# A change to a kernel

A Trainium2 kernel in Tile. Each change is traced through the code before it is run; then its result is given, and at the end why.

## The inputs

From the reference program:

~~~python
D_MODEL = 1024
BATCH = 1
SEQ = 512
DEPTH = 2
HEAD_DIM = 64
A_HEADS = 16
A_WIDTH = A_HEADS * HEAD_DIM
DILATED_PAIRS = ((128, 1), (512, 4), (2048, 16))
B_HEADS = D_MODEL // (2 * HEAD_DIM)
B_QK_WIDTH = 2 * B_HEADS * HEAD_DIM
B_V_DIM = 2 * HEAD_DIM
B_WIDTH = B_HEADS * B_V_DIM
IN_WIDTHS = (A_WIDTH, A_WIDTH, A_WIDTH, A_WIDTH,
             B_QK_WIDTH, B_QK_WIDTH, B_WIDTH, B_WIDTH,
             D_MODEL, D_MODEL)
IN_TOTAL = sum(IN_WIDTHS)
ROPE_THETA = 500000.0
ROPE_DIM = HEAD_DIM // 4
Q_BLOCK = 128
RMS_EPS = 1e-6
SUBLN_EPS = 1e-5
NEG = -1e30
kernel_name = 'hybrid_dilated_diff_gated_trunk'
_drawn_inputs = setup_inputs
def setup_inputs(seed: int = 0) -> dict:
    key = jax.random.key(seed)
    ks = jax.random.split(key, 16)
    f32 = jnp.float32
    x = jax.random.normal(ks[0], (BATCH, SEQ, D_MODEL), f32)
    norm_w = 1.0 + 0.02 * jax.random.normal(ks[1], (DEPTH, D_MODEL), f32)
    w_in = jax.random.normal(ks[2], (DEPTH, D_MODEL, IN_TOTAL), f32) * D_MODEL ** -0.5
    lambda_q1 = 0.1 * jax.random.normal(ks[3], (DEPTH, HEAD_DIM), f32)
    lambda_k1 = 0.1 * jax.random.normal(ks[4], (DEPTH, HEAD_DIM), f32)
    lambda_q2 = 0.1 * jax.random.normal(ks[5], (DEPTH, HEAD_DIM), f32)
    lambda_k2 = 0.1 * jax.random.normal(ks[6], (DEPTH, HEAD_DIM), f32)
    subln_w = 1.0 + 0.02 * jax.random.normal(ks[7], (DEPTH, B_V_DIM), f32)
    w_proj_a = jax.random.normal(ks[8], (DEPTH, A_WIDTH, D_MODEL), f32) * A_WIDTH ** -0.5
    w_proj_b = jax.random.normal(ks[9], (DEPTH, B_WIDTH, D_MODEL), f32) * B_WIDTH ** -0.5
    w_out = jax.random.normal(ks[10], (DEPTH, D_MODEL, D_MODEL), f32) * D_MODEL ** -0.5
    final_norm_w = 1.0 + 0.02 * jax.random.normal(ks[11], (D_MODEL,), f32)
    return {'x': x, 'norm_w': norm_w, 'w_in': w_in,
            'lambda_q1': lambda_q1, 'lambda_k1': lambda_k1,
            'lambda_q2': lambda_q2, 'lambda_k2': lambda_k2,
            'subln_w': subln_w, 'w_proj_a': w_proj_a, 'w_proj_b': w_proj_b,
            'w_out': w_out, 'final_norm_w': final_norm_w}
def setup_inputs(seed=0):
    import zlib
    import numpy as np
    out = dict(_drawn_inputs(seed))
    spreads = {}
    factors = {'norm_w': 3.663, 'subln_w': 8.0, 'final_norm_w': 2.828}
    for name, (base, spread) in spreads.items():
        noise = np.random.default_rng([zlib.crc32(name.encode()), seed]).standard_normal(out[name].shape)
        drawn = base * np.exp(spread * noise) if base else spread * noise
        out[name] = jnp.asarray(drawn.astype(out[name].dtype))
    for name, factor in factors.items():
        out[name] = (out[name] * factor).astype(out[name].dtype)
    return out
~~~

## The kernel

This version passes the check below. Parts that the changes do not touch are left out, as marked.

~~~python
import math
from contextlib import ExitStack
import numpy as np
import concourse.bass as bass
import concourse.tile as tile
from concourse import mybir
from concourse._compat import with_exitstack
F32 = mybir.dt.float32
F32R = mybir.dt.float32r
AF = mybir.ActivationFunctionType
OP = mybir.AluOpType
PSUM = bass.MemoryType.PSUM
DRAM = bass.MemoryType.DRAM
P = 128
T = 512
D = 1024
NB = 8
DEPTH = 2
HD = 64
SCALE = HD ** -0.5
BIG = 1e30
SWAP = [(i ^ 8) if i < 16 else i for i in range(32)]
def bits(ap):
    return ap.bitcast(F32)
@with_exitstack
def trunk_kernel(ctx: ExitStack, tc: tile.TileContext, x, xtok, ws, norm_w, subln_w, final_w, lams, negb, rope,
                 ident_in, out):
    nc = tc.nc
    fix = ctx.enter_context(tc.tile_pool(name="fix", bufs=1))
    blk = ctx.enter_context(tc.tile_pool(name="blk", bufs=32))
    wpool = ctx.enter_context(tc.tile_pool(name="wpool", bufs=3))
    att = ctx.enter_context(tc.tile_pool(name="att", bufs=2))
    tmp = ctx.enter_context(tc.tile_pool(name="tmp", bufs=10))
    small = ctx.enter_context(tc.tile_pool(name="small", bufs=4))
    psj = ctx.enter_context(tc.tile_pool(name="psj", bufs=3, space=PSUM))
    pss = ctx.enter_context(tc.tile_pool(name="pss", bufs=2, space=PSUM))
    pst = ctx.enter_context(tc.tile_pool(name="pst", bufs=2, space=PSUM))
    pso = ctx.enter_context(tc.tile_pool(name="pso", bufs=1, space=PSUM))
    dram = ctx.enter_context(tc.tile_pool(name="dram", bufs=1, space=DRAM))
    x1_dram = dram.tile([4, P, 2, T], F32, name="x1_dram")
    pa_dram = dram.tile([DEPTH, 4, P, D], F32, name="pa_dram")
    g_dram = dram.tile([DEPTH, 2, 4, P, D], F32, name="g_dram")
    v_dram = dram.tile([DEPTH, 2, 8, P, 4, P], F32, name="v_dram")
    yb_dram = dram.tile([DEPTH, 6, P, 2, T], F32, name="yb_dram")
    def b4(name):
        return blk.tile([P, 2, T], F32R, tag="b4", name=name)
    def f4(name):
        return blk.tile([P, 2, T], F32, tag="b4", name=name)
    def t2(name):
        return tmp.tile([P, T], F32, tag="t2", name=name)
    chunks, loads = plan()
    preps, need, first_prep, first_load = [], [], [], []
    n = 0
    for c, ch in enumerate(chunks):
        first_prep.append(len(preps))
        first_load.append(n)
        if ch[0] == "S":
            preps += [(c, i) for i in range(14)]
            need += [n + k for k in (3, 4, 4, 4, 5, 6, 6, 6)] + [n + 8] * 6
            n += 8
        else:
# ... lines 62 to 64 left out
            n += m
    raw, whi, wlo = {}, {}, {}
    n_load = [0]
    n_prep = [0]
    quarters = {}
    def load_to(i):
        while n_load[0] < min(i, len(loads)):
            j = n_load[0]
            if loads[j][0] == "add":
                n_load[0] += 1
                continue
            raw[j] = f4(f"raw{j}")
            to = raw[j].rearrange("p a t -> p (a t)")
            nc.sync.dma_start(to, ws[j])
            n_load[0] += 1
    def split(j, src):
        whi[j] = wpool.tile([P, 1024], F32R, tag="whi", name=f"whi{j}")
        wlo[j] = wpool.tile([P, 1024], F32R, tag="wlo", name=f"wlo{j}")
        nc.scalar.activation(whi[j], src, AF.Copy)
        nc.vector.tensor_tensor(wlo[j], src, bits(whi[j]), OP.subtract)
    def flat(t):
        return t.rearrange("p a t -> p (a t)")
    def sum_of(c, name, p, of, add):
        t = quarters[c, name, p] = f4(f"{name}_{c}{p}")
        nc.scalar.activation(flat(t), flat(of), AF.Copy, scale=-1.0)
        nc.gpsimd.dma_start(out=flat(t), in_=add, accum_op=OP.add)
    def stage_S(c, p):
        l0 = first_load[c]
        load_to(l0 + p + 1)
        quarters[c, "11", p] = raw.pop(l0 + p)
        sum_of(c, "T1", p, quarters[c, "11", p], ws[l0 + 6 + p])
    def prep_S(j, c, i):
        l0, q, p = first_load[c], quarters, i % 2
        if i < 2:
            q[c, "22", p] = raw.pop(l0 + 2 + p)
        elif i in (6, 7):
            q[c, "21", p] = raw.pop(l0 + 4 + p)
        name = ("11", "T1", "T2", "21", "T3", "22", "21")[i // 2]
        split(j, flat(q[c, name, p]))
        if i < 2:
            sum_of(c, "T3", p, q[c, "22", p], ws[l0 + 6 + p])
        elif i < 4:
            q[c, "T2", p] = f4(f"T2_{c}{p}")
            nc.vector.tensor_tensor(q[c, "T2", p], q[c, "T1", p], q[c, "22", p], OP.subtract)
        elif i in (8, 9):
            nc.vector.tensor_tensor(q[c, "21", p], q[c, "21", p], q[c, "T2", p], OP.add)
    def prep_to(i):
        while n_prep[0] <= min(i, len(preps) - 1):
            j = n_prep[0]
            c, k = preps[j]
# ... lines 115 to 117 left out
            else:
                split(j, flat(raw.pop(first_load[c] + k)))
            n_prep[0] += 1
            load_to(need[min(j + 3, len(need) - 1)])
            if j + 2 < len(preps):
                c, k = preps[j + 2]
                if chunks[c][0] == "S" and k < 2:
                    stage_S(c, k)
    chunk_no = [0]
    def next_chunk(what):
        c = chunk_no[0]
        chunk_no[0] += 1
        assert chunks[c][1] == what, (chunks[c], what)
        return c, first_prep[c]
    nw = fix.tile([P, DEPTH, NB], F32, name="nw")
    nc.sync.dma_start(nw, norm_w)
    ident = fix.tile([P, P], F32, name="ident")
    sw_in = fix.tile([P, DEPTH], F32, name="sw_in")
    nbt = fix.tile([P, 2, T], F32, name="nbt")
    ct = fix.tile([P, T], F32, name="ct")
    st = fix.tile([P, T], F32, name="st")
    rb = fix.tile([P, T], F32, name="rb")
    mhalf = fix.tile([P, 4], F32, name="mhalf")
    nc.vector.memset(mhalf, -0.5)
    pt0 = fix.tile([P, 2, 512], F32R, name="pt0")
    pt1 = fix.tile([P, 2, 640], F32R, name="pt1")
    pt2 = fix.tile([P, 2, 256], F32R, name="pt2")
    nc.gpsimd.memset(bits(pt1[:, :, 0:128]), 0.0)
    st_ = {"y": {}, "z": {}, "v": {}, "qk": {}}
    def h_block(layer, k, src):
        if k % 2 == 0 and (layer, k // 2) not in st_["hf"]:
            st_["hf"][layer, k // 2] = f4(f"hf{layer}{k // 2}")
        f = st_["hf"][layer, k // 2][:, k % 2]
        nc.scalar.activation(f, src, AF.Copy, scale=nw[:, layer, k:k + 1])
        h = b4(f"h{layer}_{k}")
        nc.vector.tensor_copy(h[:, 0], f)
        nc.vector.tensor_tensor(h[:, 1], f, bits(h[:, 0]), OP.subtract)
        st_["hnew"][k] = h
    LO, HI = slice(0, 256), slice(256, 512)
# ... lines 157 to 171 left out
    def h_split(layer, names):
        for name in names:
            for j in range(2):
                t = st_["sf"][name, j].rearrange("p k t -> p (k t)")
                s = b4(f"{name}_{layer}{j}")
                nc.scalar.activation(s[:, 0], t, AF.Copy)
                nc.vector.tensor_tensor(s[:, 1], t, bits(s[:, 0]), OP.subtract)
                st_["s"][name, j] = s
    def inv_sqrt(r, ps, scale, eps):
        nc.vector.tensor_scalar(r, ps[:, 0:4], scale, eps, OP.mult, OP.add)
        nc.gpsimd.tensor_tensor(r, r, mhalf, OP.pow)
    def square(layer, tb, c, src):
        if "ss" not in st_:
            st_["ss"] = small.tile([P, 2, 4], F32, tag="ssum", name=f"ss{layer}", bufs=2)
        ss = st_["ss"]
        scr = tmp.tile([P, T], F32, tag="t2", name=f"scr{layer}{tb}{c}")
        nc.scalar.activation(scr, src, AF.Square, accum_out=ss[:, c, tb:tb + 1])
    def rstd_cols():
        ss = st_.pop("ss")
        r = small.tile([P, 4], F32, tag="rstd", name="rstd", bufs=2)
        nc.vector.tensor_tensor(r, ss[:, 0], ss[:, 1], OP.add)
        inv_sqrt(r, r, 1.0 / D, 1e-6)
        st_["rcol"] = r
    def layer_tables():
        ps = pst.tile([P, T], F32, tag="t", name="ps_rb")
        for tb in range(4):
            nc.tensor.transpose(ps[:, tb * P:(tb + 1) * P], st_["rcol"][:, tb:tb + 1].to_broadcast([P, P]), ident)
        nc.scalar.activation(rb, ps, AF.Copy)
        nc.gpsimd.tensor_tensor(ct, rb, ct, OP.mult)
        nc.gpsimd.tensor_tensor(st, rb, st, OP.mult)
    def proj_T(what, rhs, evac, pool=None, tag="pj"):
        steps = []
        c, j0 = next_chunk(what)
        hold = {}
        def step(b, k):
            if b == 0 and k == 0:
                prep_to(j0 + 2)
            if k == 0:
                hold[b] = (pool or psj).tile([P, T], F32, tag=tag, name=f"pj{c}_{b}")
# ... lines 211 to 222 left out
        return steps
    def tok3(ps, hh, hl, wi, o, n, first, last):
        w_h, w_l = whi[wi][:, o:o + n], wlo[wi][:, o:o + n]
        nc.tensor.matmul(ps, hh, w_h, start=first, stop=False, skip_group_check=True)
        nc.tensor.matmul(ps, hh, w_l, start=False, stop=False, skip_group_check=True)
        nc.tensor.matmul(ps, hl, w_h, start=False, stop=last, skip_group_check=True)
    def proj_V(what, lhs, evac):
        steps = []
        c, j0 = next_chunk(what)
        hold = {}
        def step(tb, k):
            if tb == 0 and k == 0:
                prep_to(j0 + 2)
            if k == 0:
                hold[tb] = psj.tile([P, T], F32, tag="pj", name=f"pv{c}_{tb}")
            hb, t = lhs(k), slice(tb * P, tb * P + P)
            tok3(hold[tb][:, :256], hb[:, 0, t], hb[:, 1, t], j0 + k // 4, 256 * (k % 4), 256, k == 0, k == 7)
            if tb == 3 and k == 3:
                prep_to(j0 + 3)
            if k == 7:
                evac(tb, hold.pop(tb))
        for tb in range(4):
            for k in range(8):
                steps.append((360, lambda tb=tb, k=k: step(tb, k)))
        return steps
    ring = [0]
    def bank(name):
        ring[0] += 1
        pool, tag = (psj, "pj") if ring[0] % 5 < 3 else (pss, "s")
        return pool.tile([P, T], F32, tag=tag, name=name)
    def proj_W(what, lhs, evac):
        steps = []
        c, j0 = next_chunk(what)
        hold = {}
        def step(k, tb):
            if tb == 0 and k % 2 == 0:
                prep_to(j0 + k // 2 + 2)
            if k == 0:
                hold[tb] = bank(f"pw{c}_{tb}")
            hb, t = lhs(k), slice(tb * P, tb * P + P)
            tok3(hold[tb], hb[:, 0, t], hb[:, 1, t], j0 + k // 2, 512 * (k % 2), 512, k == 0, k == 7)
            if k == 7:
                evac(tb, hold.pop(tb))
# ... lines 266 to 269 left out
    def proj_S(what, evac, hook=None):
        steps = []
        c, j0 = next_chunk(what)
        X, Y, Z, cp = {}, {}, {}, {}
        def operand(i, kk, a):
            if i in (0, 3, 6):
                hb = st_["h"][kk + (0, 4)[i > 0]]
                o = 128 * a + (256 if i == 6 else 0)
            else:
                hb = st_["s"][{1: "S1", 2: "S2", 4: "S3", 5: "S4"}[i], kk // 2]
                o = 256 * (kk % 2) + 128 * a
            return hb[:, 0, o:o + P], hb[:, 1, o:o + P]
        def keep(name, ps, a):
            cp[name, a] = t2(f"{name}_{c}{a}")
            nc.scalar.activation(cp[name, a], ps, AF.Copy)
        def add(name, ps, a):
            t = cp.pop((name, a))
            nc.vector.tensor_tensor(t, ps, t, OP.add)
            return t
        def done(i, a):
            if i == 0:
                keep("c1", X[a], a)
            elif i == 1:
                keep("c5", Y[a], a)
            elif i == 2:
                keep("c2", X[a], a)
            elif i == 3:
                evac(a, 0, add("c1", Z.pop(a), a))
            elif i == 4:
                evac(2 + a, 1, add("c5", X[a], a))
            elif i == 5:
                evac(a, 1, add("c2", Y.pop(a), a))
            else:
                evac(2 + a, 0, X.pop(a))
        def step(i, kk, a):
            if a == 0 and kk % 2 == 0:
                prep_to(j0 + 2 * i + kk // 2 + 2)
            if kk == 0:
                if i == 0:
                    X[a] = pss.tile([P, T], F32, tag="s", name=f"X{c}_{a}")
                elif i == 1:
                    Y[a] = psj.tile([P, T], F32, tag="pj", name=f"Y{c}_{a}")
                elif i == 3:
                    Z[a] = pst.tile([P, T], F32, tag="t", name=f"Z{c}_{a}")
                if hook:
                    hook(i, a)
            ps = (X, Y, X, Z, X, Y, X)[i][a]
            hh, hl = operand(i, kk, a)
            tok3(ps, hh, hl, j0 + 2 * i + kk // 2, 512 * (kk % 2), 512, kk == 0 and i in (0, 1, 3),
                 kk == 3 and i in (3, 5, 6))
            if kk == 3:
                done(i, a)
        for i in range(7):
            for kk in range(4):
                for a in range(2):
                    steps.append((683, lambda i=i, kk=kk, a=a: step(i, kk, a)))
        return steps
    def hrhs(k):
        return st_["h"][k]
    def move(to, of):
        nc.sync.dma_start(bits(to), bits(of))
    def ev_qk(key):
        def f(b, ps):
            sw = t2(f"sw{key}{b}")
            nc.vector.stream_shuffle(sw, ps, SWAP)
            r = t2(f"rot{key}{b}")
            nc.vector.tensor_tensor(r, ps, ct, OP.mult)
            nc.gpsimd.tensor_tensor(sw, sw, st, OP.mult)
            nc.vector.tensor_tensor(r, r, sw, OP.add)
            hl = b4(f"hl{key}{b}")
            f_ = -SCALE if b == 0 else 1.0
            nc.scalar.activation(hl[:, 1], r, AF.Copy, scale=f_)
            nc.vector.scalar_tensor_tensor(hl[:, 0], r, f_, bits(hl[:, 1]), OP.mult, OP.subtract)
            if b == 0:
                qx = b4(f"qx{key}")
                for half in range(2):
                    mine = slice(64 * half, 64 * half + 64)
                    move(qx[0:64, half], hl[mine, 1])
                    move(qx[64:128, half], hl[mine, 0])
                st_["qk"][key] = [qx]
            else:
                for half in range(2):
                    kx = b4(f"kx{key}{half}")
                    mine = slice(64 * half, 64 * half + 64)
                    move(kx[0:64], hl[mine])
                    move(kx[64:128, 0], hl[mine, 1])
                    move(kx[64:128, 1], hl[mine, 0])
                    st_["qk"][key].append(kx)
        return f
    def ev_v(layer, br):
        def f(tb, half, src):
            v = t2(f"v{layer}{br}{tb}{half}") if (tb >= 2 and half == 0) else src
            nc.scalar.activation(v, src, AF.Copy, scale=st_["rcol"][:, tb:tb + 1])
            to = v_dram[layer, br, 4 * half:4 * half + 4, :, tb].rearrange("u p c -> p u c")
            nc.sync.dma_start(to, v.rearrange("p (u c) -> p u c", u=4))
        return f
    def load_v(key, store):
        store["vf"] = t2(f"vf{key}").rearrange("p (t c) -> p t c", t=4)
        nc.sync.dma_start(store["vf"], v_dram[key[0], key[1], key[2]])
    def split_v(key, store):
        n = 2 if key[1] == 0 else 1
        f = store["vf"].rearrange("p t (h d) -> p t h d", h=n)
        v = b4(f"vt{key}")
        vv = flat(v).rearrange("p (t h s d) -> p t h s d", t=4, h=n, s=2)
        nc.scalar.activation(vv[:, :, :, 0], f, AF.Copy)
        nc.vector.tensor_tensor(vv[:, :, :, 1], f, bits(vv[:, :, :, 0]), OP.subtract)
        store["v"] = flat(v).rearrange("p (t c) -> p t c", t=4)
    def ev_gate(layer, which):
        def f(tb, half, src):
            g = t2(f"g{layer}{which}{tb}{half}") if (tb >= 2 and half == 0) else src
            nc.scalar.activation(g, src, AF.Sigmoid, scale=st_["rcol"][:, tb:tb + 1])
            nc.sync.dma_start(g_dram[layer, which, tb, :, T * half:T * half + T], g)
        return f
    def ev_z(key):
        def f(b, ps):
            if b == 0:
                st_["z"][key] = att.tile([P, 2, T], F32, tag="z", name=f"z{key}")
            z = st_["z"][key]
            nc.vector.tensor_tensor(z[:, b], ps, rb, OP.mult)
            if b == 1:
                nc.scalar.activation(z, z, AF.Silu)
        return f
    def s_steps(key, half, br, store):
        qx, kx = st_["qk"][key][0], st_["qk"][key][1 + half]
        mn = small.tile([P, 4], F32, tag="mn", name=f"mn{key}{half}")
        den = small.tile([P, 4], F32, tag="den", name=f"den{key}{half}")
        pr = store["p", half] = []
        store["den", half] = den
        def s(i):
            n = (i + 1) * P
            ps = pss.tile([P, T], F32, tag="s", name=f"s{key}{half}{i}")
            q = qx[:, half, i * P:(i + 1) * P]
            if i == 1:
                p = att.tile([P, n], F32, tag="p1", bufs=3, name=f"p{key}{half}1")
            else:
                if i == 0:
                    store["pt", half] = f4(f"p{key}{half}").rearrange("p a t -> p (a t)")
                c = (896, 0, 512, 0)[i]
                p = store["pt", half][:, c:c + n]
            bias = nbt[:, br, 384 - 128 * i:512]
            if i == 0:
                nc.tensor.matmul(ps[:, :2 * P], q, kx[:, :, :P], start=True, stop=True)
                nc.vector.tensor_tensor(p, ps[:, :P], bias, OP.add)
                bias = p
                ps = ps[:, P:]
            else:
                nc.tensor.matmul(ps[:, :n], q, kx[:, 0, :n], start=True, stop=False)
                nc.tensor.matmul(ps[:, :n], q, kx[:, 1, :n], start=False, stop=True)
            nc.vector.tensor_tensor_reduce(p, ps[:, :n], bias, 1.0, 3e38, OP.add, OP.min, mn[:, i:i + 1])
            nc.scalar.activation(p, p, AF.Exp, bias=mn[:, i:i + 1], scale=-1.0, accum_out=den[:, i:i + 1])
            pr.append(p)
        return [(520, lambda i=i: s(i)) for i in range(4)]
    def t_steps(key, pr):
        def t(which):
            ps = pst.tile([P, T], F32, tag="t", name=f"t{key}{which}")
            if which == 0:
                todo = [(0, i, i * P) for i in range(4)]
                n, dst = 512, pt0[:, :, 0:512]
            elif which == 1:
                todo = [(3, 3, 0)] + [(1, i, i * P) for i in range(1, 4)]
                n, dst = 512, pt1[:, :, 128:640]
            else:
                todo = [(2, 2, 0), (2, 3, P)]
                n, dst = 256, pt2[:, :, 0:256]
            for j, i, c in todo:
                nc.tensor.transpose(ps[:, c:c + P], pr[i][:, j * P:(j + 1) * P], ident)
            nc.scalar.activation(dst[:, 0], ps[:, :n], AF.Copy)
            nc.vector.tensor_tensor(dst[:, 1], ps[:, :n], bits(dst[:, 0]), OP.subtract)
        return [(440, lambda w=w: t(w)) for w in range(3)]
    def pt_rhs(j, s):
        return [pt0[:, s, 0:512], pt1[:, s, 256:640], pt2[:, s, 0:256], pt1[:, s, 0:256]][j]
    def pt_block(j, i, s):
        t, c = ((pt0, i * P), (pt1, 256 + (i - 1) * P), (pt2, (i - 2) * P), (pt1, P))[j]
        return t[:, s, c:c + P]
    COL = [0, 128, 256, 256]
    def a_pair(layer, u):
        key = (layer, 0, u)
        store = {}
        def norm(half):
            r = small.tile([P, 4], F32, tag="r", name=f"r{key}{half}")
            nc.vector.reciprocal(r, store["den", half])
            for i in range(4):
                p = store["p", half][i]
                nc.scalar.activation(p, p, AF.Copy, scale=r[:, i:i + 1])
        def pv(half):
            o = pso.tile([P, T], F32, tag="o", name=f"o{key}{half}")
            for n, j in enumerate((0, 1, 3, 2)):
                v = store["v"][:, j, P * half:P * half + P]
                for s in range(2):
                    nc.tensor.matmul(o[:, COL[j]:], v, pt_rhs(j, s), start=(n == 0 and s == 0), stop=(n == 3 and s == 1))
            if half == 0:
                store["y"] = t2(f"y{key}")
                mine, other = slice(0, 64), slice(64, 128)
            else:
                mine, other = slice(64, 128), slice(0, 64)
            c = t2(f"c{key}{half}")
            nc.scalar.activation(c[mine], o[other], AF.Copy)
            nc.vector.tensor_tensor(store["y"][mine], o[mine], c[mine], OP.add)
        def fin():
            y = b4(f"ya{key}")
            st_["y"][layer, 0, u] = y
            f = store["y"]
            nc.vector.tensor_tensor(f, f, st_["z"][layer, 0, u // 2][:, u % 2], OP.mult)
            nc.scalar.activation(y[:, 0], f, AF.Copy)
            nc.vector.tensor_tensor(y[:, 1], f, bits(y[:, 0]), OP.subtract)
        def scores(half):
            ss = s_steps(key, half, 0, store)
            if half == 0:
                load_v(key, store)
            else:
                ss = [(0, lambda: split_v(key, store))] + ss
            w, f = ss[-1]
            ss[-1] = (w, lambda: (f(), norm(half)))
            return ss
        def values(half):
            vv = t_steps((key, half), store["p", half]) + [(1200, lambda: pv(half))]
            return vv + [(0, fin)] if half else vv
        return scores, values
    def b_head(layer, u):
        key = (layer, 1, u)
        store = {}
        def comb():
            r = small.tile([P, 4], F32, tag="rb0", name=f"rb{key}")
            q = small.tile([P, 4], F32, tag="rb1", name=f"rq{key}")
            nc.vector.reciprocal(q, store["den", 1])
            nc.vector.reciprocal(r, store["den", 0])
            nc.vector.scalar_tensor_tensor(q, q, nlam[:, layer:layer + 1], store["den", 0], OP.mult, OP.mult)
            store["r"] = r
            for i in range(4):
                p, p2 = store["p", 0][i], store["p", 1][i]
                nc.vector.scalar_tensor_tensor(p, p2, q[:, i:i + 1], p, OP.mult, OP.add)
        def pv(half):
            ps = pso.tile([P, T], F32, tag="o", name=f"o{key}{half}")
            for n in range(2):
                i = 2 * half + n
                for j in range(i + 1):
                    v = store["v"][:, j]
                    for s in range(2):
                        nc.tensor.matmul(ps[:, 256 * n:256 * n + 256], pt_block(j, i, s), v,
                                         start=(j == 0 and s == 0), stop=(j == i and s == 1))
            if half == 0:
                store["o"] = tmp.tile([P, 4, P], F32, tag="t2", name=f"of{key}")
                store["ss"] = small.tile([P, 4], F32, tag="rs", name=f"rs{key}")
            o = store["o"][:, 2 * half:2 * half + 2]
            pp = ps.rearrange("p (n s d) -> p n s d", n=2, s=2)
            nc.scalar.activation(o, pp[:, :, 0], AF.Copy)
            nc.vector.tensor_tensor(o, pp[:, :, 1], o, OP.add)
            for n in range(2):
                i = 2 * half + n
                r = store["r"][:, i:i + 1]
                scr = small.tile([P, P], F32, tag="sqs", name=f"sqs{key}{i}", bufs=2)
                nc.scalar.activation(scr, o[:, n], AF.Square, scale=r, accum_out=store["ss"][:, i:i + 1])
        def rms():
            r = store["ss"]
            inv_sqrt(r, r, 1.0 / P, 1e-5)
        def scale():
            r = store["ss"]
            nc.vector.tensor_tensor(r, r, store["r"], OP.mult)
            o = store["o"]
            nc.vector.tensor_tensor(o, o, r.unsqueeze(2).to_broadcast([P, 4, P]), OP.mult)
        def turn():
            ps = pst.tile([P, T], F32, tag="t", name=f"ot{key}")
            for tb in range(4):
                nc.tensor.transpose(ps[:, tb * P:(tb + 1) * P], store["o"][:, tb], ident)
            f = t2(f"yf{key}")
            z = st_["z"][layer, 1, u // 2][:, u % 2]
            nc.vector.scalar_tensor_tensor(f, ps, subw[:, layer:layer + 1], z, OP.mult, OP.mult)
            y = b4(f"yb{key}")
            st_["y"][layer, 1, u] = y
            nc.scalar.activation(y[:, 0], f, AF.Copy)
            nc.vector.tensor_tensor(y[:, 1], f, bits(y[:, 0]), OP.subtract)
            if u < 6:
                nc.sync.dma_start(yb_dram[layer, u], bits(y))
        def scores(half):
            ss = s_steps(key, half, 1, store)
            if half == 0:
                load_v(key, store)
            else:
                ss = [(0, lambda: split_v(key, store))] + ss
                w, f = ss[-1]
                ss[-1] = (w, lambda: (f(), comb()))
            return ss
        def values(half):
            if half == 0:
                return t_steps((key, 0), store["p", 0]) + [(900, lambda: pv(0)), (900, lambda: pv(1))]
            return [(0, rms), (0, scale), (0, lambda: None), (430, turn)]
        return scores, values
    def back(layer):
        for u in range(6):
            y = st_["y"][layer, 1, u] = b4(f"yr{layer}{u}")
            nc.sync.dma_start(bits(y), yb_dram[layer, u])
    def run(main, side=()):
        tot_m = sum(w for w, _ in main) or 1
        done, j = 0.0, 0
        n = len(side)
        for w, f in main:
            f()
            done += w
            while j < n and (j + 1) / (n + 1) <= done / tot_m:
                side[j][1]()
                j += 1
        while j < n:
            side[j][1]()
            j += 1
    def qk(layer, br, u):
        return lambda: proj_T((layer, "qk", br, u), hrhs, ev_qk((layer, br, u)))
    def zz(layer, br, s):
        return lambda: proj_T((layer, "z", br, s), hrhs, ev_z((layer, br, s)))
    def vs(layer, br):
        return lambda: proj_S((layer, "v", br), ev_v(layer, br))
    def gate(layer, which):
        return lambda: proj_S((layer, "gate", which), ev_gate(layer, which))
    pres = {}
    def pa(layer, i):
        c = slice(256 * i, 256 * i + 256)
        def pre():
            st_["pg", i] = f4(f"pg{layer}{i}").rearrange("p a (b c) -> p (a b) c", b=2)
            nc.sync.dma_start(st_["pg", i], g_dram[layer, 0, :, :, c].rearrange("t p c -> p t c"))
        def ev(tb, ps):
            t = st_["pg", i]
            nc.vector.tensor_tensor(t[:, tb], ps[:, :256], t[:, tb], OP.mult)
            if tb == 3:
                nc.sync.dma_start(pa_dram[layer, :, :, c].rearrange("t p c -> p t c"), t)
        pres[i] = pre
        return lambda: proj_V((layer, "pa", i), lambda k: st_["y"][layer, 0, k], ev)
    def turned(name, of):
        ps = pst.tile([P, T], F32, tag="t", name=name)
        for tb in range(4):
            nc.tensor.transpose(ps[:, tb * P:(tb + 1) * P], of(tb), ident)
        return ps
    def pb(layer, i):
        c = slice(T * i, T * i + T)
        m = {}
        def pre():
            for tb in range(4):
                m[tb] = f4(f"m{layer}{i}{tb}")
                nc.sync.dma_start(m[tb][:, 0], g_dram[layer, 1, tb, :, c])
                nc.sync.dma_start(m[tb][:, 1], pa_dram[layer, tb, :, c])
        def ev(tb, ps):
            g = m[tb]
            nc.vector.tensor_tensor(g[:, 0], ps, g[:, 0], OP.mult)
            nc.vector.tensor_tensor(g[:, 0], g[:, 0], g[:, 1], OP.add)
        def turn(j):
            k = 4 * i + j
            ps = turned(f"mt{layer}{k}", lambda tb: m[tb][:, 0, j * P:(j + 1) * P])
            mm = b4(f"mg{layer}{k}")
            st_["mg", k] = mm
            nc.scalar.activation(mm[:, 0], ps, AF.Copy)
            nc.vector.tensor_tensor(mm[:, 1], ps, bits(mm[:, 0]), OP.subtract)
        def turns():
            return [(300, lambda j=j: turn(j)) for j in range(4)]
        main = lambda: [(0, pre)] + proj_W((layer, "pb", i), lambda k: st_["y"][layer, 1, k], ev)
        return main, turns
    def outp(layer, i):
        c = slice(T * i, T * i + T)
        r = {}
        def pre():
            for tb in range(4):
                r[tb] = t2(f"xr{layer}{i}{tb}")
                nc.sync.dma_start(r[tb], xtok[tb, :, i])
        def ev(tb, ps):
            nc.vector.tensor_tensor(r[tb], ps, r[tb], OP.add)
            nc.sync.dma_start(x1_dram[tb, :, i], r[tb])
            square(layer + 1, tb, i, r[tb])
        def turn(j):
            h_block(layer + 1, 4 * i + j, turned(f"xt{layer}{i}{j}", lambda tb: r[tb][:, j * P:(j + 1) * P]))
        def turns():
            return [(300, lambda j=j: turn(j)) for j in range(4)]
        main = lambda: [(0, pre)] + proj_W((layer, "out", i), lambda k: st_["mg", k], ev)
        return main, turns
    xo = {}
    def final_out(layer, i):
        def pre():
            for tb in range(4):
                if i == 0:
                    xo[tb] = f4(f"xo{tb}")
                nc.sync.dma_start(xo[tb][:, i], x1_dram[tb, :, i])
        def ev(tb, ps):
            r = xo[tb][:, i]
            nc.vector.tensor_tensor(r, ps, r, OP.add)
            square(DEPTH, tb, i, r)
            if i == 1:
                ss = st_["ss"]
                rs = small.tile([P, 2], F32, tag="rf", name=f"rf{tb}")
                nc.vector.tensor_tensor(rs[:, 0:1], ss[:, 0, tb:tb + 1], ss[:, 1, tb:tb + 1], OP.add)
                nc.vector.tensor_scalar(rs[:, 0:1], rs[:, 0:1], 1.0 / D, 1e-6, OP.mult, OP.add)
                nc.gpsimd.tensor_tensor(rs[:, 1:2], rs[:, 0:1], mhalf[:, 0:1], OP.pow)
            nc.vector.tensor_tensor(r, r, fwb[:, i], OP.mult)
            if i == 1:
                nc.scalar.activation(xo[tb][:, 0], xo[tb][:, 0], AF.Copy, scale=rs[:, 1:2])
                nc.sync.dma_start(out[tb, :, 0], xo[tb][:, 0])
                nc.vector.tensor_scalar(xo[tb][:, 1], xo[tb][:, 1], rs[:, 1:2], None, OP.mult)
                nc.sync.dma_start(out[tb, :, 1], xo[tb][:, 1])
        return lambda: [(0, pre)] + proj_W((layer, "out", i), lambda k: st_["mg", k], ev)
    def chain(*parts):
        s = []
        for p in parts:
            s += p()
        return s
    st_["hnew"], st_["hf"], st_["sf"], st_["s"] = {}, {}, {}, {}
    for i in range(4):
        xt = f4(f"x0_{i}")
        st_["hf"][0, i] = xt
        if i == 0:
            for k in range(2):
                nc.sync.dma_start(xt[:, k], x[k])
                load_to(k + 1)
        else:
            nc.sync.dma_start(xt, x[2 * i:2 * i + 2].rearrange("m p t -> p m t"))
    xts = []
    for tb in range(4):
# ... lines 681 to 688 left out
    for tb in range(4):
# ... lines 690 to 694 left out
    nc.sync.dma_start(nbt, negb)
    nc.sync.dma_start(sw_in, subln_w)
    nlam = fix.tile([P, DEPTH], F32, name="nlam")
    subw = fix.tile([P, DEPTH], F32, name="subw")
    def lambdas():
        lam_t = t2("lam_t")
        nc.sync.dma_start(lam_t, bass.AP(tensor=lams.tensor, offset=lams.offset, ap=[[0, P], [1, DEPTH * 4 * HD]]))
        lam_in = lam_t.rearrange("p (l i d) -> p l i d", l=DEPTH, i=4)
        e = small.tile([P, DEPTH, 2], F32, tag="lam", name="lam_e", bufs=1)
        scr = small.tile([P, HD], F32, tag="lams", name="lam_s", bufs=1)
        for layer in range(DEPTH):
# ... lines 706 to 709 left out
        for layer in range(DEPTH):
            init = 0.8 - 0.6 * math.exp(-0.3 * layer)
            nc.vector.tensor_tensor(nlam[:, layer:layer + 1], e[:, layer, 1:2], e[:, layer, 0:1], OP.subtract)
            nc.vector.tensor_scalar(nlam[:, layer:layer + 1], nlam[:, layer:layer + 1], -init, None, OP.add)
            nc.vector.tensor_scalar(subw[:, layer:layer + 1], sw_in[:, layer:layer + 1], 1.0 - init, None, OP.mult)
    for layer in range(DEPTH):
        st_["h"] = dict(st_["hnew"])
        st_["hnew"] = {}
        heads = [a_pair(layer, u) for u in range(8)] + [b_head(layer, u) for u in range(8)]
        late = []
        t = []
        for i, pool, tag in ((0, pss, "s"), (1, psj, "pj")):
            t += proj_T((layer, "z", 0, i), hrhs, lambda b, ps, e=ev_z((layer, 0, i)): late.append((e, b, ps)), pool, tag)
        def tables():
            rstd_cols()
            layer_tables()
            for e, b, ps in late:
                e(b, ps)
            late.clear()
        run(t[:25] + [(0, lambda: h_sums(layer, ("S1", "S2"))), (0, lambda: h_split(layer, ("S1", "S2"))), (0, tables)] + t[25:])
        for e, b, ps in late:
            e(b, ps)
        if layer == 0:
            lambdas()
        g = gate(layer, 0)()
        run(g[:4] + [(0, lambda: h_sums(layer, ("S3", "S4")))] + g[4:12] + [(0, lambda: h_split(layer, ("S3", "S4")))] + g[12:])
        run(vs(layer, 0)())
        run(gate(layer, 1)())
        run(qk(layer, 0, 0)())
        run(vs(layer, 1)())
        todo = {"qk": qk, "z": zz, "pa": pa}
        for w, names in enumerate(WINDOWS):
            side = []
            for half in range(2):
                here = heads[w][0](half)
                side += mix(here, heads[w - 1][1](half)) if w else here
            main = chain(*[todo[n[0]](layer, *n[1:]) for n in names])
            main = [(0, pres[n[1]]) for n in names if n[0] == "pa"] + main
            run(main + [(0, lambda: back(layer))] if w == 15 else main, side)
        last = layer + 1 == DEPTH
        b = [pb(layer, i) for i in range(2)]
        rest = heads[15][1](0) + heads[15][1](1) + [(0, lambda: None)] * 2
        if last:
            fwb = f4("fwb")
            nc.sync.dma_start(fwb, bass.AP(tensor=final_w.tensor, offset=final_w.offset, ap=[[0, P], [1, D]]))
            run(b[0][0](), rest)
            run(b[1][0](), b[0][1]())
            run(final_out(layer, 0)(), b[1][1]())
            run(final_out(layer, 1)())
        else:
            o = [outp(layer, i) for i in range(2)]
            run(b[0][0](), rest)
            run(b[1][0](), b[0][1]())
            run(b[1][1]())
            run(o[0][0]())
            nc.sync.dma_start(ct, rope[0])
            nc.sync.dma_start(st, rope[1])
            run(o[1][0](), o[0][1]())
            run(o[1][1]())
def mix(a, b):
    n, m = len(a), len(b)
    steps = [((i + 0.5) / n, 0, a[i]) for i in range(n)] + [((i + 0.6) / m, 1, b[i]) for i in range(m)]
    return [s[2] for s in sorted(steps, key=lambda s: s[:2])]
def windows():
    w = [[] for _ in range(16)]
    for u in range(1, 16):
        w[u - 1].append(("qk", u // 8, u % 8))
    for s, at in ((2, 3), (3, 5), (4, 7), (5, 11), (6, 13), (7, 15)):
        w[at].insert(0, ("z", s // 4, s % 4))
    for i, at in enumerate((9, 10, 12, 14)):
        w[at].append(("pa", i))
    return w
WINDOWS = windows()
def plan():
    chunks, loads = [], []
    r = np.arange
    for layer in range(DEPTH):
        order = [("z", 0, 0), ("z", 0, 1), ("gate", 0), ("v", 0), ("gate", 1), ("qk", 0, 0), ("v", 1)] + [n for w in WINDOWS for n in w]
        order += [(n, i) for n in ("pb", "out") for i in range(2)]
        for n in order:
            kind = {"gate": "S", "v": "S", "qk": "T", "z": "T", "pa": "V", "pb": "W", "out": "W"}[n[0]]
            chunks.append((kind, (layer, *n)))
            mat = n[0] if n[0] in ("pa", "pb", "out") else "in"
            if kind == "S":
                c = 8192 + 1024 * n[1] if n[0] == "gate" else 2048 + 4096 * n[1]
                f = [r(c, c + 512), r(c + 512, c + 1024)]
                for kh, p, fh in ((0, 0, 0), (0, 1, 0), (1, 0, 1), (1, 1, 1), (1, 0, 0), (1, 1, 0), (0, 0, 1), (0, 1, 1)):
                    loads.append((kind if kh >= fh else "add", mat, layer, 512 * kh + 256 * p, 256, f[fh]))
            elif kind == "W":
                for p in range(4):
                    loads.append((kind, mat, layer, 256 * p, 256, r(512 * n[1], 512 * n[1] + 512)))
            else:
                if n[0] == "qk":
                    q = 4096 * n[1] + 128 * n[2]
                    c = np.concatenate([r(q, q + 128), r(q + 1024, q + 1152)])
# ... lines 805 to 807 left out
                for p in range(2):
                    loads.append((kind, mat, layer, 512 * p, 512, c))
    return chunks, loads
def stream(mats):
    loads = plan()[1]
    o = np.empty((len(loads), P, 1024), np.float32)
    for i, (_, mat, layer, r0, n, c) in enumerate(loads):
        w = mats[mat][layer, r0:r0 + n, c[0]:c[0] + len(c)] if c[-1] - c[0] == len(c) - 1 else mats[mat][layer, r0:r0 + n][:, c]
        o[i].reshape(P, n // P, len(c))[:] = w.reshape(n // P, P, len(c)).transpose(1, 0, 2)
    return o
def tables():
    f = np.float32
    a = np.arange(0, 16, 2, dtype=f) / f(16)
    inv = f(1.0) / np.power(500000.0, a.astype(np.float64)).astype(f)
    ang = np.arange(T, dtype=f)[:, None] * inv[None, :].astype(f)
    c, s = np.cos(ang.astype(np.float64)).astype(f), np.sin(ang.astype(np.float64)).astype(f)
    rope = np.zeros((2, P, T), f)
    rope[0] = 1.0
    for h in (0, 64):
        for half in range(2):
# ... lines 828 to 838 left out
def kernel(x, norm_w, w_in, lambda_q1, lambda_k1, lambda_q2, lambda_k2, subln_w, w_proj_a, w_proj_b, w_out,
# ... lines 840 to 856 left out
    args = [nc.dram_tensor(f"{n}_d", a.shape, mybir.dt.from_np(a.dtype), kind="ExternalInput").ap()
            for n, a in arrays.items()]
    o = nc.dram_tensor("out_d", (4, P, 2, T), F32, kind="ExternalOutput").ap()
# ... lines 860 to 865 left out
~~~

## The check

Each version is built for the chip and then run in the instruction-level simulator with its race detector on. The run must end, and the outputs must be finite and agree with the reference within bounds. A version can fail by a data race, a semaphore race, a deadlock, NaN or inf, wrong values, a read of memory that it has not written, or a refusal by the build. The simulator fills memory that was never written with NaN and refuses most reads of bytes that still belong to an earlier tile. Tile gives a tile its slot at its first write; tiles of one tag take their slots in the order in which the code first writes them, while other ready work may be reordered; a deadlock over slots is found when the kernel is built. The race detector takes semaphore waits and drains, with what follows from them, as order. Queue order serves between TensorE's matmuls and transposes, except in the row-tile case below; on another engine it does not order a compute instruction's write after an earlier compute instruction's read, whatever the distance. It also counts as data races, when nothing orders them, two engines on one PSUM bank and 32-partition quadrant, reads included; two matmuls from different row tiles of one tiling mode into one bank and quadrant; and two Pool instructions in which different Q7 cores both read or both write the same 16 partitions, the cores being counted from each operand's start partition. A wait on an engine's compute instruction covers its earlier compute instructions. Most reads of SBUF or PSUM bytes last written under another tensor's name are refused, padding included.

## Change 1, to the kernel above

~~~diff
--- before.py
+++ after.py
@@ -19,6 +19,7 @@
 HD = 64
 SCALE = HD ** -0.5
 BIG = 1e30
+LAG = 6000
 SWAP = [(i ^ 8) if i < 16 else i for i in range(32)]
 def bits(ap):
     return ap.bitcast(F32)
@@ -26,8 +27,9 @@
 def trunk_kernel(ctx: ExitStack, tc: tile.TileContext, x, xtok, ws, norm_w, subln_w, final_w, lams, negb, rope,
                  ident_in, out):
     nc = tc.nc
+    ctx.enter_context(tc.manual_schedule(engines={mybir.EngineType.PE}))
     fix = ctx.enter_context(tc.tile_pool(name="fix", bufs=1))
-    blk = ctx.enter_context(tc.tile_pool(name="blk", bufs=32))
+    blk = ctx.enter_context(tc.tile_pool(name="blk", bufs=29))
     wpool = ctx.enter_context(tc.tile_pool(name="wpool", bufs=3))
     att = ctx.enter_context(tc.tile_pool(name="att", bufs=2))
     tmp = ctx.enter_context(tc.tile_pool(name="tmp", bufs=10))
@@ -73,8 +75,11 @@
             if loads[j][0] == "add":
                 n_load[0] += 1
                 continue
-            raw[j] = f4(f"raw{j}")
-            to = raw[j].rearrange("p a t -> p (a t)")
+            if loads[j][0] == "S":
+                t = f4(f"raw{j}")
+            else:
+                t = wpool.tile([P, 2, T], F32, tag="raw", name=f"raw{j}")
+            raw[j], to = t, flat(t)
             nc.sync.dma_start(to, ws[j])
             n_load[0] += 1
     def split(j, src):
@@ -327,7 +332,7 @@
     def hrhs(k):
         return st_["h"][k]
     def move(to, of):
-        nc.sync.dma_start(bits(to), bits(of))
+        nc.gpsimd.dma_start(bits(to), bits(of))
     def ev_qk(key):
         def f(b, ps):
             sw = t2(f"sw{key}{b}")
@@ -361,7 +366,7 @@
             v = t2(f"v{layer}{br}{tb}{half}") if (tb >= 2 and half == 0) else src
             nc.scalar.activation(v, src, AF.Copy, scale=st_["rcol"][:, tb:tb + 1])
             to = v_dram[layer, br, 4 * half:4 * half + 4, :, tb].rearrange("u p c -> p u c")
-            nc.sync.dma_start(to, v.rearrange("p (u c) -> p u c", u=4))
+            nc.scalar.dma_start(to, v.rearrange("p (u c) -> p u c", u=4))
         return f
     def load_v(key, store):
         store["vf"] = t2(f"vf{key}").rearrange("p (t c) -> p t c", t=4)
@@ -378,7 +383,7 @@
         def f(tb, half, src):
             g = t2(f"g{layer}{which}{tb}{half}") if (tb >= 2 and half == 0) else src
             nc.scalar.activation(g, src, AF.Sigmoid, scale=st_["rcol"][:, tb:tb + 1])
-            nc.sync.dma_start(g_dram[layer, which, tb, :, T * half:T * half + T], g)
+            nc.scalar.dma_start(g_dram[layer, which, tb, :, T * half:T * half + T], g)
         return f
     def ev_z(key):
         def f(b, ps):
@@ -390,12 +395,13 @@
                 nc.scalar.activation(z, z, AF.Silu)
         return f
     def s_steps(key, half, br, store):
-        qx, kx = st_["qk"][key][0], st_["qk"][key][1 + half]
-        mn = small.tile([P, 4], F32, tag="mn", name=f"mn{key}{half}")
-        den = small.tile([P, 4], F32, tag="den", name=f"den{key}{half}")
-        pr = store["p", half] = []
-        store["den", half] = den
         def s(i):
+            if i == 0:
+                store["mn", half] = small.tile([P, 4], F32, tag="mn", name=f"mn{key}{half}")
+                store["den", half] = small.tile([P, 4], F32, tag="den", name=f"den{key}{half}")
+                store["p", half] = []
+            qx, kx = st_["qk"][key][0], st_["qk"][key][1 + half]
+            mn, den, pr = store["mn", half], store["den", half], store["p", half]
             n = (i + 1) * P
             ps = pss.tile([P, T], F32, tag="s", name=f"s{key}{half}{i}")
             q = qx[:, half, i * P:(i + 1) * P]
@@ -419,8 +425,9 @@
             nc.scalar.activation(p, p, AF.Exp, bias=mn[:, i:i + 1], scale=-1.0, accum_out=den[:, i:i + 1])
             pr.append(p)
         return [(520, lambda i=i: s(i)) for i in range(4)]
-    def t_steps(key, pr):
+    def t_steps(key, store, half):
         def t(which):
+            pr = store["p", half]
             ps = pst.tile([P, T], F32, tag="t", name=f"t{key}{which}")
             if which == 0:
                 todo = [(0, i, i * P) for i in range(4)]
@@ -475,14 +482,14 @@
         def scores(half):
             ss = s_steps(key, half, 0, store)
             if half == 0:
-                load_v(key, store)
+                ss = [(0, lambda: load_v(key, store))] + ss
             else:
                 ss = [(0, lambda: split_v(key, store))] + ss
             w, f = ss[-1]
             ss[-1] = (w, lambda: (f(), norm(half)))
             return ss
         def values(half):
-            vv = t_steps((key, half), store["p", half]) + [(1200, lambda: pv(half))]
+            vv = t_steps((key, half), store, half) + [(1200, lambda: pv(half))]
             return vv + [(0, fin)] if half else vv
         return scores, values
     def b_head(layer, u):
@@ -539,11 +546,11 @@
             nc.scalar.activation(y[:, 0], f, AF.Copy)
             nc.vector.tensor_tensor(y[:, 1], f, bits(y[:, 0]), OP.subtract)
             if u < 6:
-                nc.sync.dma_start(yb_dram[layer, u], bits(y))
+                nc.gpsimd.dma_start(yb_dram[layer, u], bits(y))
         def scores(half):
             ss = s_steps(key, half, 1, store)
             if half == 0:
-                load_v(key, store)
+                ss = [(0, lambda: load_v(key, store))] + ss
             else:
                 ss = [(0, lambda: split_v(key, store))] + ss
                 w, f = ss[-1]
@@ -551,13 +558,23 @@
             return ss
         def values(half):
             if half == 0:
-                return t_steps((key, 0), store["p", 0]) + [(900, lambda: pv(0)), (900, lambda: pv(1))]
+                return t_steps((key, 0), store, 0) + [(900, lambda: pv(0)), (900, lambda: pv(1))]
             return [(0, rms), (0, scale), (0, lambda: None), (430, turn)]
         return scores, values
     def back(layer):
         for u in range(6):
             y = st_["y"][layer, 1, u] = b4(f"yr{layer}{u}")
             nc.sync.dma_start(bits(y), yb_dram[layer, u])
+    def merge(main, side):
+        done, j = 0.0, 0
+        for w, f in main:
+            f()
+            done += w
+            while j < len(side) and side[j][0] <= done:
+                side[j][1]()
+                j += 1
+        for _, f in side[j:]:
+            f()
     def run(main, side=()):
         tot_m = sum(w for w, _ in main) or 1
         done, j = 0.0, 0
@@ -579,18 +596,19 @@
         return lambda: proj_S((layer, "v", br), ev_v(layer, br))
     def gate(layer, which):
         return lambda: proj_S((layer, "gate", which), ev_gate(layer, which))
-    pres = {}
+    def pres_of(layer, i):
+        def pre():
+            c = slice(256 * i, 256 * i + 256)
+            st_["pg", i] = f4(f"pg{layer}{i}").rearrange("p a (b c) -> p (a b) c", b=2)
+            nc.sync.dma_start(st_["pg", i], g_dram[layer, 0, :, :, c].rearrange("t p c -> p t c"))
+        return pre
     def pa(layer, i):
         c = slice(256 * i, 256 * i + 256)
-        def pre():
-            st_["pg", i] = f4(f"pg{layer}{i}").rearrange("p a (b c) -> p (a b) c", b=2)
-            nc.sync.dma_start(st_["pg", i], g_dram[layer, 0, :, :, c].rearrange("t p c -> p t c"))
         def ev(tb, ps):
             t = st_["pg", i]
             nc.vector.tensor_tensor(t[:, tb], ps[:, :256], t[:, tb], OP.mult)
             if tb == 3:
-                nc.sync.dma_start(pa_dram[layer, :, :, c].rearrange("t p c -> p t c"), t)
-        pres[i] = pre
+                nc.gpsimd.dma_start(pa_dram[layer, :, :, c].rearrange("t p c -> p t c"), t)
         return lambda: proj_V((layer, "pa", i), lambda k: st_["y"][layer, 0, k], ev)
     def turned(name, of):
         ps = pst.tile([P, T], F32, tag="t", name=name)
@@ -629,7 +647,7 @@
                 nc.sync.dma_start(r[tb], xtok[tb, :, i])
         def ev(tb, ps):
             nc.vector.tensor_tensor(r[tb], ps, r[tb], OP.add)
-            nc.sync.dma_start(x1_dram[tb, :, i], r[tb])
+            nc.gpsimd.dma_start(x1_dram[tb, :, i], r[tb])
             square(layer + 1, tb, i, r[tb])
         def turn(j):
             h_block(layer + 1, 4 * i + j, turned(f"xt{layer}{i}{j}", lambda tb: r[tb][:, j * P:(j + 1) * P]))
@@ -738,27 +756,32 @@
         run(qk(layer, 0, 0)())
         run(vs(layer, 1)())
         todo = {"qk": qk, "z": zz, "pa": pa}
-        for w, names in enumerate(WINDOWS):
-            side = []
-            for half in range(2):
-                here = heads[w][0](half)
-                side += mix(here, heads[w - 1][1](half)) if w else here
-            main = chain(*[todo[n[0]](layer, *n[1:]) for n in names])
-            main = [(0, pres[n[1]]) for n in names if n[0] == "pa"] + main
-            run(main + [(0, lambda: back(layer))] if w == 15 else main, side)
+        main, side = [], []
+        for w in range(17):
+            names = WINDOWS[w] if w < 16 else []
+            here = [heads[w][0](half) if w < 16 else [] for half in range(2)]
+            there = [heads[w - 1][1](half) if w else [] for half in range(2)]
+            steps = mix(here[0], there[0]) + mix(here[1], there[1])
+            new = [(0, pres_of(layer, n[1])) for n in names if n[0] == "pa"]
+            new += chain(*[todo[n[0]](layer, *n[1:]) for n in names])
+            if w == 15:
+                new.append((0, lambda: back(layer)))
+            if w == 16:
+                b = [pb(layer, i) for i in range(2)]
+                new = b[0][0]()
+            start, length = sum(m[0] for m in main), sum(m[0] for m in new) * (0.7 if w == 16 else 1)
+            side += [(start + LAG * (w < 16 or 0.5) + length * (j + 1) / (len(steps) + 1), f) for j, (_, f) in enumerate(steps)]
+            main += new
+        merge(main, side)
         last = layer + 1 == DEPTH
-        b = [pb(layer, i) for i in range(2)]
-        rest = heads[15][1](0) + heads[15][1](1) + [(0, lambda: None)] * 2
         if last:
             fwb = f4("fwb")
             nc.sync.dma_start(fwb, bass.AP(tensor=final_w.tensor, offset=final_w.offset, ap=[[0, P], [1, D]]))
-            run(b[0][0](), rest)
             run(b[1][0](), b[0][1]())
             run(final_out(layer, 0)(), b[1][1]())
             run(final_out(layer, 1)())
         else:
             o = [outp(layer, i) for i in range(2)]
-            run(b[0][0](), rest)
             run(b[1][0](), b[0][1]())
             run(b[1][1]())
             run(o[0][0]())
@@ -775,7 +798,7 @@
     for u in range(1, 16):
         w[u - 1].append(("qk", u // 8, u % 8))
     for s, at in ((2, 3), (3, 5), (4, 7), (5, 11), (6, 13), (7, 15)):
-        w[at].insert(0, ("z", s // 4, s % 4))
+        w[at].append(("z", s // 4, s % 4))
     for i, at in enumerate((9, 10, 12, 14)):
         w[at].append(("pa", i))
     return w
~~~

### Trace

1. The diff, in order.
   - `LAG = 6000` is added.
   - `manual_schedule(engines={PE})` is entered, so PE keeps the traced order.
   - `blk` goes from 32 to 29 slots of 4096 B.
   - Raw loads other than S move to `wpool` tag `raw`, 3 slots.
   - The `move`, `yb_dram`, `pa_dram` and `x1_dram` writes go to the gpsimd queue. The `v_dram` and `g_dram` writes go to the scalar queue.
   - `mn`, `den` and `pr` are made in `s(0)`. `t_steps` reads `store["p", half]` late. `load_v` becomes a step.
   - `merge` is added. `pres` becomes `pres_of`.
   - The window loop becomes one main/side list of 17 windows, and `b[0][0]()` is now part of it.
   - z chunks are appended after qk in `windows()`.

2. Space. `blk` gives back 3 x 4096 = 12288 B per partition, and `raw` takes 3 x 4096 = 12288 B. The sum is unchanged.

3. Queues. Every moved DMA is a plain copy with equal dtypes (F32 views) between SBUF and SBUF or DRAM. The DMA page of the Trainium skill allows these from ACT and GpSimd. The DRAM tiles are pool tiles, so Tile tracks write to read by semaphore. Both sides of each `move` step partitions in dim 0 only. Closed.

4. Load plan against z order. `plan()` iterates the same `WINDOWS`, and `next_chunk` asserts the name. The new main puts `pres_of` first, then `chain` in `names` order, so chunks are claimed in plan order. `b[0][0]()` is called at w = 16, after all windows and before the other W chunks. Order holds.

5. Is z written before its reader is traced? Some of `proj_T` is left out. Its printed tile does 16 three-matmul steps of 512 columns, taken at about 683 as in the other chunks, so a T chunk is about 10928. In window 11 main is qk then z, and z ends at start + 21856. The `turn` of head 10 is side index 17 or 18 of 19, so its position is at least start + 6000 + 21856 x 18/20 = start + 25670. That is after z. In window 15, z ends at 10928 and the `turn` of head 14 is at about 15835. Fine.

6. z slots (`att`, 2). z(0,2) in window 3 needs the `fin` of head 1. Window 2's side ends within 6000 of window 3's start, while z begins at 10928. Windows 5, 7, 11, 13 and 15 leave the same margin or more. Appending z is what secures this.

7. `back(layer)` is traced at start15 + 10928. The last `yb_dram` write, by head 13, is in window 14's side and ends before start15 + 6000. The `pa` chunk in window 9 reads y7 after 10928, and `fin` of head 7 comes before 6000. Both precede.

8. `b4` slots, is 29 enough? In an S chunk there are h 8, S splits 8, quarters up to 8 or 9, and qx/kx 3, giving 27 or 28. In windows 9 to 14 there are h 8, ya 8, pg 1, current qk 3, next qk with hl 4, p tiles 2 and v 1, giving 27. In window 8 the sum is about 26. `h_sums` is partly left out, and by the printed names the peak there is about 28. Tight, but no excess is visible.

9. PSUM under a fixed PE order. The pools are `psj` 3, `pss` 2, `pst` 2 and `pso` 1. In windows 0 to 14 main uses `psj` only, one tile at a time, and the side uses `pss`, `pst` and `pso`, each evacuated right after its matmuls. No circular wait arises there.

10. Window 15 into 16 is different. Formerly every score step of head 15 was traced before `b[0][0]()`, with only `heads[15][1]` alongside it. Now window 15's side positions are start15 + 6000 + 10928 x (j+1)/20. With start16 = start15 + 10928, the half 1 steps are:
   - `s(0)`, j = 12: start16 + 2175
   - `s(1)`, j = 14: start16 + 3268
   - `s(2)`, j = 16: start16 + 4361
   - `s(3)`, j = 17: about start16 + 4907

   These four score steps run inside `proj_W`.

11. Which banks does `proj_W` hold then? The loop lines are left out, but `step(k, tb)`, `prep_to` at `tb == 0 and k % 2 == 0`, and only 3 `whi` slots for the chunk's four weight tiles point to k outermost. Four tiles are then opened at k = 0 and `evac` runs only at k = 7. `bank` does `ring[0] += 1` and takes `psj` when `ring[0] % 5 < 3`. In layer 0, pb0 draws 1, 2, 3, 4, which is psj, psj, pss, pss. Both `pss` slots belong to `pw` tb 2 and tb 3 from main steps 2 and 3 (done 2049 and 2732) until step 30 or later.

12. Merge by hand. After step 2 done is 2049, below 2175. After step 3 it is 2732, so `s(0)` of half 1 is emitted, asking for a `pss` tile tagged `"s"`. Both slots are held. Could another order help? The release of `pw` tb 2 needs its k = 7 matmuls and then its vector read, and those matmuls stand after `s(0)`'s matmul in the PE order. A ready-based scheduler could let the `pw` matmuls pass, but the PE engine is under manual schedule. So `s(0)` waits for the slot, the slot waits for k = 7, and k = 7 waits behind `s(0)`.

13. Does the estimated weight matter? Emission of `s(1)` to `s(3)` is spread up to about 4900 past start16, and the four opening steps end near 2732. A T weight somewhat different from 683 moves the `s` positions by a few hundred and leaves at least `s(2)` and `s(3)` after the opening. In layer 1 the draws 17 to 20 give residues 2, 3, 4, 0, again with both `pss` slots taken.

14. Remaining places. Window 16's `turn` is at 3000 + 15299 x 0.9 = 16770, before k = 7 at 19124, so y7 is known when it is read. The late `store["p", half]` reads follow their `s` steps, since values come one window later. Neither fails.

15. Weighing. No race, wrong value or unwritten read was found. The slot cycle over `pss` at the start of pb0 holds whenever PE keeps its traced order, and it would be found at build time. The reservations are the hidden loop of `proj_W` and the exact behaviour of the manual schedule. The forecast is a deadlock.

Verdict before the run: it deadlocks (chance of passing: 17 in 100).

### Result

The version deadlocked.

~~~text
DeadlockException: Deadlock detected!
Tile raw94_6052 (needed by I-6053, InstDMACopy from kernel.py::83) is waiting for a slot of tag 'raw' of pool 'wpool' (bufs=3); all of that tag's slots are held by raw91_5754, raw92_5845, raw93_5940.
Tile whi115_6048 (needed by I-6050, InstActivation from kernel.py::88) is waiting for a slot of tag 'whi' of pool 'wpool' (bufs=3); all of that tag's slots are held by whi112_5750, whi113_5841, whi114_5936.
Tile s(0, 1, 7)10_5986 (needed by I-5988, InstMatmult from kernel.py::417) is waiting for a slot of tag 's' of pool 'pss' (bufs=2); all of that tag's slots are held by pw32_2_5974, pw32_3_5980.
If the tiles on a line above must be live at the same time, raise bufs= for their tag or give some of them another tag.
  line 883, in kernel: with tile.TileContext(nc, schedule_with_timeline_sim=True) as tc:
~~~

## Trying a fix

Step 12 found it. Tile s(0, 1, 7)10 is head 15's half 1 `s(0)`; pw32_2 and pw32_3 hold both slots of `pss`. The waits of whi115 and raw94 are likely downstream of stalled PE. The repair must leave scores one `pss` slot, in layer 1 too.

~~~diff
--- before.py
+++ after.py
@@ -768,4 +768,5 @@
                 new.append((0, lambda: back(layer)))
             if w == 16:
+                ring[0] = -1
                 b = [pb(layer, i) for i in range(2)]
                 new = b[0][0]()
~~~

Resetting the ring per layer makes pb0 draw 0, 1, 2, 3: three `psj` banks and one `pss`. The other `pss` slot serves the four score steps in turn, each released by its vector read. Later W chunks take at most two `pss` and three `psj`, with no scores beside them. PSUM stays at 8 banks. The risk is a hidden wait further on, over the 29 `blk` slots in layer 1 or in left-out lines; passing looks more likely. Chance of passing: 76 in 100.

The patched version passed the check.

The run confirms that leaving one `pss` slot to the scores lets the kernel build and pass; the patched version was not run on a chip. Nothing suggests that the reset hides the wait: pb0 no longer takes both slots, so the patch removes the slot cycle itself. It keeps the whole change and alters only which banks the W chunks draw; both `out` chunks of a layer may still hold both `pss` slots. No other printed W chunk has score steps beside it.

## Why change 1 failed

Tile gives a slot at the first write, and PE under `manual_schedule` keeps its traced order. A tile therefore must not be opened on PE between the opening and the last matmuls of accumulators that hold every slot of its tag. The rule comes from the slot rules of the check and from the kernel's code, not from a skill page. Before the change, the last window's `run` traced all of head 15's scores before `b[0][0]()` opened its banks, so no score tile stood among pb0's matmuls.

On a chip. The build stops while the instructions are being ordered, so no program exists and nothing reaches a chip.

The trace in hindsight. The forecast was right, and by the right cause. Step 5 is false in one number: "the `turn` of head 14 is at about 15835". The tie at 0.9 in `mix` puts the score step first, so `turn` has j = 18 and stands at 6000 + 10928 x 19/20 = 16382; its conclusion stands. Step 11 inferred k outermost from left-out lines, and the names of two `pw32` tiles held together bear it out. The order that step 12 gives to PE is borne out too: `whi112`, which serves k = 0 and 1 of pb0, is still held, so the matmuls of k = 1 did not pass the waiting score step. The 683 per step of the T and W chunks, used from step 5 to step 14, was an estimate, since their weights stand in left-out lines; the message fits it. The `b4` count of step 8 also leaned on left-out lines; the message names no `blk` tile, and the patched version passed with 29.

To carry over. When side work is delayed against a main stream whose engine keeps traced order, compute where the last side steps land, and check whether the next main phase by then holds every slot of a tag they need.
